# A change to a kernel

A Trainium2 kernel in raw Bass. Each change is traced through the code before it is run; then its result is given, and at the end why.

## The inputs

From the reference program:

~~~python
D_MODEL = 1024
BATCH = 1
SEQ = 256
DEPTH = 2
FOURIER_WIDTH = D_MODEL // 2
FOURIER_GROUPS = 4
CONV_WIDTH = D_MODEL // 2
CONV_KERNEL = 31
HEAD_DIM = 64
N_Q_HEADS = D_MODEL // HEAD_DIM
N_KV_HEADS = N_Q_HEADS // 4
WINDOW = 128
BLOCK = 128
ROPE_THETA = 10000.0
N_EXPERTS = 16
EXPERT_FF = D_MODEL
CAPACITY_FACTOR = 2
EPS = 1e-6
N_EVEN = (DEPTH + 1) // 2
N_ODD = DEPTH // 2
F32 = jnp.float32
D_FF = 2816
Q_BLOCK = 128
N_BRANCH = 3
SB_HEADS = 8
SB_HD = 64
MLA_HEADS = 8
MLA_NOPE = 64
MLA_ROPE = 32
MLA_V = 64
MLA_Q_LORA = 256
MLA_KV_LORA = 128
NSA_HEADS = 8
NSA_GROUPS = 2
NSA_REP = NSA_HEADS // NSA_GROUPS
NSA_HD = 64
CMP_LEN = 32
CMP_STRIDE = 16
CMP_HIDDEN = 128
SLC_LEN = 64
SLC_TOPK = 16
SLC_Q_CHUNK = 64
WIN = 512
FORCE_SCORE = 1e3
NEG_INF = -1e30
SB_W = SB_HEADS * SB_HD
NSA_KV_W = NSA_GROUPS * NSA_HD
N_IN = sum(IN_SIZES)
_drawn_inputs = setup_inputs
def setup_inputs(seed=0):
    out = dict(first_inputs(seed))
    for name, value in second_inputs(seed + 1).items():
        if name != "x":
            out[name + "_2"] = value
    return out
def setup_inputs(seed=0):
    import zlib
    import numpy as np
    out = dict(_drawn_inputs(seed))
    spreads = {}
    factors = {'mix_norm_g': 7.908,
     'ffn_norm_g': 4.654,
     'conv_b': 5.565,
     'conv_ln_g': 8.0,
     'conv_ln_b': 8.0,
     'attn_sink': 8.0,
     'router_b': 8.0,
     'mla_q_norm_2': 8.0,
     'mla_kv_norm_2': 5.108,
     'mla_qk_gain_q_2': 8.0,
     'mla_qk_gain_k_2': 8.0,
     'nsa_q_gain_2': 8.0,
     'nsa_k_gain_2': 8.0}
    for name, (base, spread) in spreads.items():
        noise = np.random.default_rng([zlib.crc32(name.encode()), seed]).standard_normal(out[name].shape)
        drawn = base * np.exp(spread * noise) if base else spread * noise
        out[name] = __import__('jax').numpy.asarray(drawn.astype(out[name].dtype))
    for name, factor in factors.items():
        out[name] = (out[name] * factor).astype(out[name].dtype)
    return out
~~~

## The kernel

This version passes the check below. Parts that the changes do not touch are left out, as marked.

~~~python
import itertools
import math
import numpy as np
import concourse.bass as bass
from concourse import mybir
from concourse.alu_op_type import AluOpType as ALU
F32 = mybir.dt.float32
I32 = mybir.dt.int32
F32R = mybir.dt.float32r
ACT = mybir.ActivationFunctionType
AX = mybir.AxisListType
P = 128
S = 256
TT = S // P
D = 1024
KT = D // P
EPS = 1e-6
NEG = -1e30
N_EXP, CAP = 16, 32
GRP = P // CAP
N_GRP = N_EXP // GRP
# ... lines 22 to 26 left out
CMP_N = (S - 32) // 16 + 1
# ... lines 28 to 34 stand in the diff
ROPE_STEPS = 6
# ... lines 36 to 38 left out
class Event:
    def __init__(self, nc, name, keys):
        self.name, self.sem, self.n = name, nc.alloc_semaphore("s_" + name), 0
        self.place = {key if type(key) is tuple else (key,): i + 1 for i, key in enumerate(keys)}
    def at(self, *key):
        key = key[0] if len(key) == 1 and type(key[0]) is tuple else key
        return self.sem, self.place[key]
    def inc(self, *key):
        key = key[0] if len(key) == 1 and type(key[0]) is tuple else key
        self.n += 1
        assert self.place[key] == self.n, (self.name, key, self.place[key], self.n)
        return self.sem, 1
class Line:
    def __init__(self, nc, name):
        self.sem, self.n, self.now = nc.alloc_semaphore("s_own_" + name), 0, None
    def own(self):
        self.n += 1
        self.now = (self.sem, self.n)
        return self.sem, 1
    def ev(self, event, *key):
        step = event.inc(*key)
        self.now = event.at(*key)
        return step
def keys(*dims):
    return list(itertools.product(*[range(d) if type(d) is int else d for d in dims]))
def run(steps):
    for _ in steps:
        pass
# ... lines 67 to 83 left out
def constants():
# ... lines 85 to 100 left out
    c["strict"] = np.concatenate([strict, np.ones((P, P)), strict], 1)
# ... lines 102 to 108 stand in the diff
    c["cos64"], c["sin64"] = _tiles(cos), _tiles(sin)
    cos, sin = _rope(np.arange(S), 16)
    c["cos32"], c["sin32"] = _tiles(cos), _tiles(sin)
    ends = np.arange(16) * 16 + 31
# ... lines 113 to 124 left out
COLS = [("c", 8), ("mix_norm_g", 16), ("ffn_norm_g", 16), ("ada_b", 96), ("conv_w", 124), ("conv_b", 4),
        ("conv_ln_g", 4), ("conv_ln_b", 4), ("ffn1_norm_2", 16), ("mix_norm_2", 16), ("ffn2_norm_2", 16),
        ("mla_q_norm_2", 4), ("mla_kv_norm_2", 2), ("cmp_pos_k_2", 64), ("cmp_pos_v_2", 64)]
ROWS = [("attn_sink", 16), ("router_b", 32), ("mla_qk_gain_q_2", 192), ("mla_qk_gain_k_2", 192),
        ("nsa_q_gain_2", 128), ("nsa_k_gain_2", 128)]
def _offsets(parts):
    out, at = {}, 0
# ... lines 132 to 150 left out
    return np.ascontiguousarray(np.concatenate([np.asarray(x[n]).reshape(1, k) for n, k in ROWS], 1))
def build(nc, A, consts, n_col, n_row):
    T, V, C, G, Y = nc.tensor, nc.vector, nc.scalar, nc.gpsimd, nc.sync
    def sb(name, *shape, dt=F32):
        return nc.alloc_sbuf_tensor(name, [P, *shape], dt)
# ... lines 156 to 161 stand in the diff
    gates_b = [sb(f"gate_b{n}", D) for n in range(2)]
    mods = [sb(f"mod_cols{n}", 16) for n in range(2)]
    mods_ahead = sb("mods_ahead", 24)
    gain_col = sb("gain_col", 8)
    cond = sb("cond", KT, 32)
    stat = sb("stat", 64)
    off, at = {}, 0
# ... lines 169 to 172 left out
    col_off, _ = _offsets(COLS)
    row_off, _ = _offsets(ROWS)
# ... lines 175 to 178 left out
    arena_at = -(-nc.sbuf_base // 32) * 32
# ... lines 180 to 186 stand in the diff
        a, n = off[name]
        return const_sb[:, a:a + n]
# ... lines 189 to 191 left out
    def row(name, a=0, n=None):
        o, full = row_off[name]
        return row_sb[:, o + a:o + a + (n or full - a)]
    def shaped(v, shape):
        names = "abcd"[:len(shape)]
        if len(shape) == 1:
            return v
        return v.rearrange(f"p ({' '.join(names)}) -> p {' '.join(names)}", **dict(zip(names, shape[:-1])))
    class Room:
        def __init__(self, plain, rounded, size, at=0):
            self.plain, self.rounded, self.size, self.top = plain, rounded, size, at
        def take(self, *shape, rounded=False):
            a, n = self.top, int(np.prod(shape))
            self.top += n
            assert self.top <= self.size, self.top
            return shaped((self.rounded if rounded else self.plain)[:, a:a + n], shape)
# ... lines 208 to 213 left out
    def wide(ap, n):
        return ap.unsqueeze(1).broadcast_to([ap.shape[0], n, ap.shape[1]])
    def deep(ap, n):
        return ap.unsqueeze(2).broadcast_to([ap.shape[0], ap.shape[1], n])
# ... lines 218 to 243 left out
    at_.bufs = [(r.take(4, S), r.take(2, 4, P), r.take(32)) for _ in range(2)]
# ... lines 245 to 259 stand in the diff
    moe = [moe_space(0), moe_space(1)]
    r, a = lent_from(0), arena_from(0)
    ff = Space()
    cut_bufs[("ff", 0)] = [(r.take(SLOT, rounded=True), r.take(SLOT, rounded=True)) for _ in range(2)]
    ff.hT_high = r.take(KT, S, rounded=True)
    ff.silu, ff.hid = r.take(S), r.take(2, S)
# ... lines 266 to 291 left out
    mx.bufs = [(r.take(4, S), r.take(2, 4, P), r.take(32)) for _ in range(2)]
# ... lines 293 to 302 left out
    mx.E, mx.pT = a.take(8, 32), a.take(8, P)
# ... lines 304 to 311 left out
    E.inputs = nc.alloc_semaphore("s_inputs")
    E.cond_a = Event(nc, "cond_silu", keys(1))
    E.cond_v = Event(nc, "cond", ["zero", 0])
    E.mod_half = Event(nc, "mod_products", keys(4, 6, 2))
    E.mod_part = Event(nc, "mod_parts", keys(4, 6))
    E.mod_cols = Event(nc, "mod_columns", [(m, c) for m in range(4) for c in range(2 if m == 2 else 1)])
    E.mod_biased = Event(nc, "mod_biased", [(m, c) for m in range(4) for c in range(2 if m == 2 else 1)])
    E.mod_gate = Event(nc, "mod_gate", [(m, n) for m in (0, 1, 3) for n in range(2)])
# ... lines 320 to 326 stand in the diff
    E.hT_act = Event(nc, "hT_act", [(u, k) for u in range(4) for k in range(KT) if u in split_shift or k % 2])
    E.hT_high = Event(nc, "hT_high", [(u, k) for u in range(11) if u in split_shift + split_gain for k in range(KT)])
    E.hT_dve = Event(nc, "hT_dve", [(u, k) for u in range(11) if u != 4 for k in range(KT) if u not in routed or k % 2 == 0])
# ... lines 330 to 332 left out
    E.cut_high, E.cut_low = Event(nc, "cut_high", pieces), Event(nc, "cut_low", pieces)
    final = {(st, c, n - 1) for st, c, n in stages if st != "mi"} | {("mo", c, p) for c in range(2) for p in (1, 3, 5)}
    products = {"fc": 6, "at": 6, "ff": FT, "mi": 9, "mo": 0}
    E.cut_used = Event(nc, "cut_multiplied", [(st, c, p) for st, c, n in stages for p in range(products[st], n)
                                              if (st, c, p) not in final])
    E.rows = Event(nc, "rows_product", [(st, c, p, b) for st, c, n in stages for p in range(n) if (st, c, p) in final
                                        for b in range(4)])
    E.fc_pe = Event(nc, "fc_pe", [("in", n) for n in range(12)] + [("ch", g) for g in range(4)] +
                    [("seq", g) for g in range(4)] + [("mean", 0), ("var", 0)])
    E.fc_act = Event(nc, "fc_act", [("sig", n) for n in range(4)] + [("uf", n) for n in range(4)] +
                     [("mid", g) for g in range(4)] + [("yf", g) for g in range(4)] + [("std", 0)] +
                     [(s, n) for n in range(4) for s in ("silu", "yc")])
    E.fc_dve = Event(nc, "fc_dve", [(s, 2 * h + n) for h in range(2) for s in ("uv", "glu") for n in range(2)] +
                     [("tap", n) for n in range(4 * CONV_K)] + [("yf", g) for g in range(4)] +
                     [("cen", 0), ("sq", 0), ("var", 0), ("norm", 0)] + [("yc", n) for n in range(4)])
    E.zeroed = Event(nc, "pool_zeroed", ["glu", ("TB", 0), ("TB", 1)])
    E.qkv = Event(nc, "qkv", keys(6))
    E.at_dve = Event(nc, "at_dve", ["ang", "abs", ("raw", 0), ("raw", 1), ("raw", 2), "roped"])
    E.at_act = Event(nc, "at_act", ["sin", "cos"])
# ... lines 352 to 367 stand in the diff
    E.hid_high, E.hid_low = Event(nc, "ffn_hid_high", keys(4, FT)), Event(nc, "ffn_hid_low", keys(4, FT))
# ... lines 369 to 371 left out
    E.score = Event(nc, "score", keys(n_unit))
    E.masked = Event(nc, "masked", keys(n_unit))
    E.neg_max = Event(nc, "neg_max", keys(n_unit))
    E.expd = Event(nc, "exp", keys(n_unit))
    E.probs = Event(nc, "probs", keys(n_unit))
    E.turned, E.probs_T = Event(nc, "probs_turned", unit_parts), Event(nc, "probs_T", unit_parts)
    E.pv = Event(nc, "pv", keys(n_unit))
    E.o_out = Event(nc, "o_out", keys(n_unit))
    E.mi_pe = Event(nc, "mi_pe", keys(2, [("f", n) for n in range(10)] + [("t", n) for n in range(4)] + ["gates"]))
    E.mi_act = Event(nc, "mi_act", keys(2, [("f", n) for n in range(1, 10, 2)] + [("t", n) for n in range(2)] + ["gates"]))
    E.mi_dve = Event(nc, "mi_dve", keys(2, [("f", n) for n in range(0, 10, 2)] + [("t", n) for n in range(2)]))
    E.fill = Event(nc, "fill", keys(2, 8, TT, 2))
    E.filled = Event(nc, "filled", keys(2, 8, TT))
    E.sb_z, E.sb_o = Event(nc, "sb_z", keys(2, 4)), Event(nc, "sb_o", keys(2, 4))
    E.sb_pe = Event(nc, "sb_pe", [(l, s, n) for l in range(2) for s, n in
                                  [("z", 0)] + [(s, m) for n in range(4) for s, m in (("suffix", n), ("z", n + 1), ("pv", n)) if m < 4]])
    E.sb_ln, E.sb_w = Event(nc, "sb_ln", keys(2, 4)), Event(nc, "sb_w", keys(2, 4))
    E.sb_sp, E.sb_add = Event(nc, "sb_softplus", keys(2, 4)), Event(nc, "sb_add", keys(2, 4))
    E.ml_pe = Event(nc, "mla_pe", keys(2, [("c", k) for k in range(3)] + [("q", n) for n in range(4)] +
                                       [("kv", n) for n in range(4)] + [("qT", h) for h in range(8)] + [("kT", h) for h in range(8)]))
    E.ml_act = Event(nc, "mla_act", keys(2, ["sqrt"] + [("v", n) for n in range(4)] + ["q_sqrt"] +
                                         [("qT", h) for h in range(1, 8, 2)] + ["k_sqrt"] + [("kT", h) for h in range(1, 8, 2)]))
    E.ml_dve = Event(nc, "mla_dve", keys(2, ["var", "low", ("c", 0), ("c", 1), ("c", 2)] + [("q", n) for n in range(4)] +
                                         [("k", n) for n in range(4)] + ["q_var", "q"] + [("qT", h) for h in range(0, 8, 2)] +
                                         ["k_var", "k"] + [("kT", h) for h in range(0, 8, 2)]))
    E.cm_pe = Event(nc, "cmp_pe", keys(2, [(s, c) for c in range(2) for s in ("h0", "h1", "turn", "out")] + ["kcT"]))
    E.cm_act = Event(nc, "cmp_act", keys(2, [("gelu", 0), ("gelu", 1), "sqrt"]))
    E.cm_dve = Event(nc, "cmp_dve", keys(2, [(s, c) for c in range(2) for s in ("TB", "hT", "out")] + ["var", "dup", "kcT"]))
# ... lines 400 to 438 left out
    def sync_program():
        turn, landed, owner = [0, N_SLOT], [0] * N_SLOT, [None] * N_SLOT
        def load(name, freed, *pieces):
            n = turn[0]
            turn[0] = (n + 1) % turn[1]
            if owner[n] is not None:
                Y.wait_ge(*owner[n])
            for view, src in pieces:
                Y.dma_start(view(ring_sb[:, n, :]), src).then_inc(slot_sem[n], 16)
                landed[n] += 16
            owner[n] = freed
            got[name] = (ring_sb[:, n, :], slot_sem[n], landed[n])
# ... lines 451 to 534 left out
        for i in range(6):
            piece("at", 0, i, half_chunk(A["attn_w_qkv"][0], i % 2, i // 2 * 512, 512))
        modulation(3, 0, 12)
        gate_bias(3)
        for i in range(4):
            piece("at", 0, 6 + i, rows_piece(A["attn_w_out"][0], 2 * i, 2))
# ... lines 541 to 553 stand in the diff
        def mm(out, lhsT, rhs, start, stop, **kw):
            return T.matmul(out, lhsT, rhs, start=start, stop=stop, **kw)
        def tp(out, in_):
            k = in_.shape[0]
            return T.transpose(out, in_, ident[0:k, 0:k])
# ... lines 559 to 687 left out
        def experts(layer, ahead):
            m, u = moe[layer], norm_of_moe[layer]
            to_hT(u)
            slot, *landed = got["router", layer]
# ... lines 692 to 736 stand in the diff
                    for kk in range(2):
                        k = kp * 2 + kk
                        for n in range(2):
                            for j, (slot, *landed) in enumerate(slots):
                                if kk + n == 0:
                                    T.wait_ge(*landed)
                                i = mm(psum[32 * j:32 * j + 32, banks[n], :], lhs[:, k, 32 * j:32 * j + 32],
                                       slot[:, kk * D + n * 512:kk * D + (n + 1) * 512], k == 0, k == KT - 1,
                                       tile_position=(0, 32 * j))
                                if kk + n == 2:
                                    i.then_inc(*E.moe_mm.inc(layer, g, mat, kp, j))
# ... lines 748 to 759 stand in the diff
                        i = tp(psum[:, 4 + n, (k % 4) * P:(k % 4 + 1) * P], m.hid[:, k * P:(k + 1) * P])
# ... lines 761 to 770 stand in the diff
# ... lines 771 to 779 left out
            def back(u, n):
                probs, PT, _ = bufs[n % 2]
# ... lines 782 to 1155 left out
    def scalar_program():
        def af(out, a, f, **kw):
            return C.activation(out, a, f, **kw)
# ... lines 1159 to 1173 left out
        def modulation(m, banks):
            part, b0 = part_of[m], banks
            for n in range(6):
# ... lines 1177 to 1182 left out
                af(part[:, n, :], psum[:, b0[n % 2], :], ACT.Copy).then_inc(*act.ev(E.mod_part, m, n))
# ... lines 1184 to 1186 left out
            for n in range(2):
                C.wait_ge(*E.mod_gate.at(m, n))
# ... lines 1189 to 1195 stand in the diff
            C.wait_ge(*E.norm_dve.at(u, "r"))
            af(xn[:, 0, :], x[:, 0, :], ACT.Copy, scale=stat[:, 4:5]).then_inc(*act.ev(E.norm_act, u, "x0"))
        def shifted_hT(u, mod_cols):
            high = mix_parts[0]
            for k in range(KT):
                C.wait_ge(*E.hT_pe.at(u, k))
                af(hT[:, k, :], psum[:, k % 4, 0:S], ACT.Identity, scale=gain_col[:, k:k + 1],
                   bias=mod_cols[:, k:k + 1]).then_inc(*act.ev(E.hT_act, u, k))
# ... lines 1204 to 1209 left out
        def fourier(ahead):
# ... lines 1211 to 1240 left out
            for ch in range(4):
                af(fc.conv[:, ch, :], fc.conv2[:, ch, :], ACT.Silu, scale=col("conv_ln_g", ch, 1),
                   bias=col("conv_ln_b", ch, 1)).then_inc(*act.ev(E.fc_act, ("silu", ch)))
# ... lines 1244 to 1249 left out
        def experts(layer, ahead):
            m, u = moe[layer], norm_of_moe[layer]
            normalise(u)
            for k in range(1, KT, 2):
                C.wait_ge(*E.hT_pe.at(u, k))
# ... lines 1255 to 1275 stand in the diff
                    C.wait_ge(*E.moe_dve.at(layer, g - 1, ("hid", 1)))
                C.wait_ge(*E.moe_mm.at(layer, g, "gate", 3, 3))
# ... lines 1278 to 1285 stand in the diff
                w = u["keys"] * P
# ... lines 1287 to 1292 left out
            def back(u, n):
                PT = bufs[n % 2][1]
# ... lines 1295 to 1503 left out
    def vector_program():
        def tt(out, a, b, op):
            return V.tensor_tensor(out, a, b, op)
        def ts(out, a, s1, s2=None, op0=ALU.mult, op1=None):
            if op1 is None:
                return V.tensor_scalar(out, a, s1, None, op0)
            return V.tensor_scalar(out, a, s1, s2, op0, op1)
        def stt(out, a, s, b, op0, op1):
            return V.scalar_tensor_tensor(out, a, s, b, op0, op1)
        def cp(out, a):
            return V.tensor_copy(out, a)
        def red(out, a, op):
            return V.tensor_reduce(out, a, AX.X, op)
        def alone(instruction):
            instruction.then_inc(*dve.own())
            V.wait_ge(*dve.now)
# ... lines 1520 to 1535 left out
        def modulation(m, banks):
# ... lines 1537 to 1546 left out
# ... lines 1547 to 1553 stand in the diff
            V.wait_ge(*E.norm_act.at(u, "sq"))
            ts(stat[:, 2:4], stat[:, 0:2], 1.0 / D, EPS, ALU.mult, ALU.add).then_inc(*dve.ev(E.norm_dve, u, "mean"))
            V.wait_ge(*E.norm_act.at(u, "sqrt"))
            V.reciprocal(stat[:, 4:6], stat[:, 2:4]).then_inc(*dve.ev(E.norm_dve, u, "r"))
            V.wait_ge(*dve.now)
            ts(xn[:, 1, :], x[:, 1, :], stat[:, 5:6]).then_inc(*dve.ev(E.norm_dve, u, "x1"))
# ... lines 1560 to 1568 left out
        def scaled_hT(u, high, low, scale):
            for k in range(KT):
# ... lines 1571 to 1574 left out
                stt(low[:, k, :], psum[:, k % 4, 0:S], s1, high[:, k, :].bitcast(F32), ALU.mult, ALU.subtract).then_inc(
                    *dve.ev(E.hT_dve, u, k))
        def add_gated(st, which, u):
            V.wait_ge(*E.gate_out.at(which, 1))
            for t in range(TT):
                for n in range(2):
                    half = slice(n * 512, (n + 1) * 512)
# ... lines 1582 to 1588 stand in the diff
            gain(0, "mix_norm_g", mods[0], (0, 0))
# ... lines 1590 to 1647 left out
        def experts(layer, ahead):
            m, u = moe[layer], norm_of_moe[layer]
            E16 = slice(0, N_EXP)
            gain(layer, "ffn_norm_g", mods[1], (2 * layer + 1, 0))
            normalise(u)
            for k in range(0, KT, 2):
# ... lines 1654 to 1744 stand in the diff
# ... lines 1745 to 1747 left out
                own = probs[:, :, 0:w]
# ... lines 1749 to 1751 left out
                stt(own, ps, u["scale"], wide(u["mask"], 4), ALU.mult, ALU.add).then_inc(*dve.ev(E.masked, base + n))
# ... lines 1753 to 1852 left out
        def swiglu(call, norm, layer):
# ... lines 1854 to 1859 left out
            for f in range(FT):
# ... lines 1861 to 1864 left out
                tt(ff.hid[:, f % 2, :], psum[:, b, S:2 * S], ff.silu, ALU.mult).then_inc(*dve.ev(E.hid, call, f))
                V.wait_ge(*E.hid_high.at(call, f))
                tt(ff.hid_low[:, f, :], ff.hid[:, f % 2, :], ff.hid_high[:, f, :].bitcast(F32), ALU.subtract).then_inc(
                    *dve.ev(E.hid_low, call, f))
                next(pieces)
            for _ in range(FT // 2 - 1):
                next(pieces)
            for b in range(4):
# ... lines 1873 to 1879 stand in the diff
            V.wait_ge(*dve.now)
            alone(tt(tmp, v, v, ALU.mult))
            yield
            alone(red(sums, t4, ALU.add))
            ts(sums, sums, 1.0 / width, EPS, ALU.mult, ALU.add).then_inc(*dve.ev(*var))
# ... lines 1885 to 2053 left out
        def mixer(l):
# ... lines 2055 to 2087 left out
            for br in range(3):
# ... lines 2089 to 2091 left out
                for t in range(TT):
                    for n in range(2):
                        b = 4 * (br % 2) + 2 * t + n
                        ys, half = mx.y[:, t, n * 512:(n + 1) * 512], slice(n * 512, (n + 1) * 512)
# ... lines 2096 to 2098 left out
                        else:
                            alone(tt(mx.prod[:, n, :], mx.merge[:, br, t, half], psum[:, b, :], ALU.mult))
                            tt(ys, ys, mx.prod[:, n, :], ALU.add).then_inc(*dve.ev(E.merged, l, br, 2 * t + n))
            for k in range(KT):
                V.wait_ge(*E.yT_high.at(l, k))
                tt(mx.yT_low[:, k, :], psum[:, 4 + k % 4, 0:S], mx.yT_high[:, k, :].bitcast(F32), ALU.subtract).then_inc(
                    *dve.ev(E.yT_low, l, k))
            run(pieces)
            for b in range(4):
# ... lines 2108 to 2114 stand in the diff
        cp(cond[:, :, :], deep(stat[:, 0:8], 32)).then_inc(*dve.ev(E.cond_v, 0))
        run(modulation(0, [0, 1]))
        ahead = modulation(2, [6, 7])
        fourier(ahead)
# ... lines 2119 to 2122 left out
        slot, *landed = got["final_norm"]
# ... lines 2124 to 2131 stand in the diff
            swiglu(2 * layer + 1, "ffn2_norm_2", layer)
# ... lines 2133 to 2155 left out
def declare(nc, arrays):
    A = {}
    for n, a in arrays.items():
        A[n] = nc.dram_tensor("in_" + n, a.shape, mybir.dt.from_np(a.dtype), kind="ExternalInput").ap()
    A["out"] = nc.dram_tensor("out_dram", (1, S, D), F32, kind="ExternalOutput").ap()
    return A
# ... lines 2162 to 2168 stand in the diff
    r = run_bass_kernel_spmd(nc, [{"in_" + n: a for n, a in arrays.items()}], core_ids=[0])
    return r.results[0]["out_dram"]
~~~

## The check

Each version is built for the chip and then run in the instruction-level simulator with its race detector on. The run must end, and the outputs must be finite and agree with the reference within bounds. A version can fail by a data race, a semaphore race, a deadlock, NaN or inf, wrong values, a read of memory that it has not written, or a refusal by the build. The simulator fills memory that was never written with NaN and refuses most reads of bytes that still belong to an earlier tile. The race detector takes semaphore waits and drains, with what follows from them, as order. Queue order serves between TensorE's matmuls and transposes, except in the row-tile case below; on another engine it does not order a compute instruction's write after an earlier compute instruction's read, whatever the distance. It also counts as data races, when nothing orders them, two engines on one PSUM bank and 32-partition quadrant, reads included; two matmuls from different row tiles of one tiling mode into one bank and quadrant; and two Pool instructions in which different Q7 cores both read or both write the same 16 partitions, the cores being counted from each operand's start partition. A wait on an engine's compute instruction covers its earlier compute instructions. Most reads of SBUF or PSUM bytes last written under another tensor's name are refused, padding included.

## Change 1, to the kernel above

~~~diff
--- before.py
+++ after.py
@@ -28,7 +28,7 @@
 C_SBQ, C_SBK, C_SBV, C_CQ, C_CKV, C_KR = 0, 512, 1024, 1536, 1792, 1920
 C_NQ, C_CK, C_CV, C_SK, C_SV, C_WK, C_WV, C_GATE, C_MERGE = 1952, 2464, 2592, 2720, 2848, 2976, 3104, 3232, 3256
 SLOT = 2048
-N_SLOT = 12
+N_SLOT = 13
 LENT = 6
 CONV_STEPS = (4, 3)
 ROUTER_STEPS = (5, 2, 1)
@@ -102,7 +102,7 @@
     c["strict_add"] = np.concatenate([np.where(strict, 0.0, NEG), np.zeros((P, P)), np.where(strict, 0.0, NEG)], 1)
     c["mean"] = np.full((P, P), 1.0 / CONV_CH)
     c["pick"] = np.repeat((i % 32 == 0).astype(np.float32)[:, None], P, 1)
-    c["iota"] = np.repeat(np.arange(CAP)[None, :], P, 0)
+    c["iota"] = np.repeat(np.arange(1, CAP + 1)[None, :], P, 0)
     inv = (np.float32(10000.0) ** (-np.arange(0, HD, 2, dtype=np.float32) / np.float32(HD))).astype(np.float32)
     c["inv"] = np.repeat(inv[None, :], P, 0)
     cos, sin = _rope(np.arange(S), 32)
@@ -156,6 +156,7 @@
     ring_at = -(-nc.sbuf_base // 32) * 32
     ring_sb = sb("ring", N_SLOT, SLOT)
     x = sb("x", TT, D)
+    xn_at = -(-nc.sbuf_base // 32) * 32
     xn = sb("xn", TT, D)
     hT_at = -(-nc.sbuf_base // 32) * 32
     hT = sb("hT", KT, S)
@@ -180,7 +181,7 @@
     arena = sb("arena", ARENA)
     psum = nc.alloc_psum_tensor("psum", [P, 8, 512], F32)
     arena_r = nc.alloc_sbuf_tensor_at("arena_r", [P, ARENA], F32R, offset=arena_at)
-    hT_r = nc.alloc_sbuf_tensor_at("hT_r", [P, TT, D], F32R, offset=hT_at)
+    xn_r = nc.alloc_sbuf_tensor_at("xn_r", [P, TT, D], F32R, offset=xn_at)
     lent_r = nc.alloc_sbuf_tensor_at("lent_r", [P, LENT * SLOT], F32R, offset=ring_at + (N_SLOT - LENT) * SLOT * 4)
     lent_f = ring_sb[:, N_SLOT - LENT:, :].rearrange("p n c -> p (n c)")
     def K(name):
@@ -245,15 +246,14 @@
     def moe_space(layer):
         m = Space()
         r = arena_from(6 * 512 if layer == 0 else 0)
-        m.xg, m.y = r.take(N_GRP + 1, KT, P), r.take(D)
-        m.xn_high = shaped(arena_r[:, r.top:r.top + TT * D], (TT, D))
-        m.xn_low = hT_r[:, :, :]
-        m.stage, m.hid, m.hidT = r.take(KT, P), r.take(D), r.take(KT, P)
+        m.xg, m.y = r.take(N_GRP, KT, P), r.take(D)
+        m.xn_high, m.xn_low = r.take(TT, D, rounded=True), xn_r[:, :, :]
+        m.hid, m.hidT = r.take(D), r.take(KT, P)
         m.gated = m.hid
         m.slotT, m.work, m.work2, m.affT = (m.y[:, n * S:(n + 1) * S] for n in range(4))
         m.aff = r.take(TT, N_EXP)
         m.sel_r = r.take(TT, N_EXP, CAP, rounded=True)
-        m.ret, m.ret_now = r.take(N_GRP + 1, S), r.take(S)
+        m.ret = r.take(N_GRP, S)
         m.slot_tok = r.take(TT, N_EXP)
         m.sel_gated = m.hidT.rearrange("p (t a) c -> p t (a c)", t=TT)
         return m
@@ -320,7 +320,7 @@
     E.gate_out = Event(nc, "gate_rows", [(m, n) for m in (0, 1, 2, 3) for n in range(2)])
     E.spread_v, E.spread_p = Event(nc, "spread_wide", keys(1)), Event(nc, "spread_products", keys(1))
     split_shift, split_gain, whole_hT, routed = (0, 2), (5, 6, 7, 8, 9, 10), (6, 9), (1, 3)
-    E.x_new = Event(nc, "x_new", keys(11))
+    E.x_new = Event(nc, "x_new", keys(11, TT))
     E.norm_act = Event(nc, "norm_act", keys(11, ("sq", "sqrt", "x0")))
     E.norm_dve = Event(nc, "norm_dve", keys(11, ("mean", "r", "x1")))
     E.hT_pe = Event(nc, "hT_turned", [(u, k) for u in range(11) if u != 4 for k in range(KT)])
@@ -352,16 +352,20 @@
     E.at_turn = Event(nc, "at_turned", keys(12))
     E.at_even, E.at_odd = Event(nc, "at_even", keys(6)), Event(nc, "at_odd", keys(6))
     E.at_o_high, E.at_o_low = Event(nc, "at_o_high", keys(1)), Event(nc, "at_o_low", keys(1))
-    E.rt_pe = Event(nc, "router_pe", keys(2, ["logits", "aff", "slots"] + [("gather", k) for k in range(4)] + ["ret"] +
-                                          [("gather", k) for k in range(4, 8)]))
-    E.rt_dve = Event(nc, "router_dve", keys(2, ["max", ("xn_low", 0), ("xn_low", 1), "aff", "slots", "slot_tok", "sel",
-                                                "gated", ("xg", 0), ("xg", 2), "ret", ("xg", 4), ("xg", 6), "stage"]))
-    E.rt_act = Event(nc, "router_act", keys(2, ["exp", ("xn_high", 0), ("xn_high", 1)] + [("xg", k) for k in (1, 3, 5, 7)]))
+    E.rt_pe = Event(nc, "router_pe", keys(2, ["logits", "turn", "aff", "slots"] + [("first", n) for n in range(4)] + ["ret"] +
+                                          [("gather", k) for k in range(KT)]))
+    E.rt_dve = Event(nc, "router_dve", keys(2, [("xn_low", 0), ("xn_low", 1), "logits", "max", "aff", "slots", "slot_tok", "sel0",
+                                                "sel"] + [("first", n) for n in (0, 2)] + ["gated", "ret"] +
+                                            [("xg", k) for k in (0, 2, 4, 6)]))
+    E.rt_act = Event(nc, "router_act", keys(2, [("xn_high", 0), ("xn_high", 1), "exp"] + [("first", n) for n in (1, 3)] +
+                                            [("xg", k) for k in (1, 3, 5, 7)]))
     E.moe_mm = Event(nc, "moe_products", keys(2, N_GRP, ("gate", "up", "down"), KT // 2, GRP))
     E.moe_pe = Event(nc, "moe_pe", keys(2, N_GRP, [("turn", 0), ("turn", 1), ("back", 0), ("back", 1), ("back", 2), ("back", 3)]))
-    E.moe_act = Event(nc, "moe_act", keys(2, N_GRP, [("silu", 0), ("silu", 1), ("y", 0)]))
-    E.moe_dve = Event(nc, "moe_dve", keys(2, N_GRP, ["stage", ("hid", 0), ("hidT", 0), ("hid", 1), ("hidT", 1), ("y", 1),
-                                                     ("back", 0), ("back", 1), ("back", 2), ("back", 3), "ret"]))
+    E.moe_act = Event(nc, "moe_act", keys(2, N_GRP, [("silu", 0), ("silu", 1)]))
+    last = [(N_GRP - 1, ("back", 1)), (N_GRP - 1, ("back", 3))]
+    E.moe_dve = Event(nc, "moe_dve", [
+        key for key in keys(2, N_GRP, [("hid", 0), ("hidT", 0), ("hid", 1), ("hidT", 1), ("y", 0), ("y", 1),
+                                       ("back", 0), ("back", 1), ("back", 2), ("back", 3)]) if key[1:] not in last])
     E.up = Event(nc, "ffn_up", keys(4, FT))
     E.silu = Event(nc, "ffn_silu", keys(4, FT))
     E.hid = Event(nc, "ffn_hid", keys(4, FT))
@@ -541,13 +545,13 @@
         take_back(E.rows.at("at", 0, 9, 3))
         router(1)
         experts(1)
-        load("final_norm", E.x_new.at(4), (lambda s: s[:, 0:D], A["final_norm_g"].partition_broadcast(P)))
+        load("final_norm", E.x_new.at(4, 1), (lambda s: s[:, 0:D], A["final_norm_g"].partition_broadcast(P)))
         lend()
         for layer in range(2):
             swiglu(2 * layer, A["ffn1_wi_2"][layer], A["ffn1_wo_2"][layer])
             mixer(layer)
             swiglu(2 * layer + 1, A["ffn2_wi_2"][layer], A["ffn2_wo_2"][layer])
-        Y.wait_ge(*E.x_new.at(10))
+        Y.wait_ge(*E.x_new.at(10, 1))
         Y.dma_start(A["out"].rearrange("a (t p) d -> p (a t) d", p=P), x[:, :, :]).then_inc(E.stored, 16)
         Y.wait_ge(E.stored, 16)
     def tensor_program():
@@ -692,45 +696,52 @@
             T.wait_ge(*landed)
             T.wait_ge(*E.hT_act.at(u, 7))
             T.wait_ge(*E.hT_dve.at(u, 6))
+            for k in range(KT):
+                i = mm(psum[0:N_EXP, 0, 0:S], slot[:, k * 16:(k + 1) * 16], hT[:, k, :], k == 0, k == KT - 1)
+            i.then_inc(*E.rt_pe.inc(layer, "logits"))
+            next(ahead, None)
+            T.wait_ge(*E.rt_dve.at(layer, "logits"))
             for t in range(TT):
-                for k in range(KT):
-                    i = mm(psum[:, 0, t * 16:t * 16 + 16], hT[:, k, t * P:(t + 1) * P], slot[:, k * 16:(k + 1) * 16],
-                           k == 0, k == KT - 1)
-            i.then_inc(*E.rt_pe.inc(layer, "logits"))
-            for t in range(TT):
-                next(ahead, None)
+                i = tp(psum[:, 1, t * 16:t * 16 + 16], m.work[0:N_EXP, t * P:(t + 1) * P])
+            i.then_inc(*E.rt_pe.inc(layer, "turn"))
+            next(ahead, None)
             T.wait_ge(*E.rt_dve.at(layer, "aff"))
             for t in range(TT):
-                i = tp(psum[0:N_EXP, 1, t * P:(t + 1) * P], m.aff[:, t, :])
+                i = tp(psum[0:N_EXP, 2, t * P:(t + 1) * P], m.aff[:, t, :])
             i.then_inc(*E.rt_pe.inc(layer, "aff"))
             for _ in range(ROUTER_STEPS[0]):
                 next(ahead, None)
             T.wait_ge(*E.rt_dve.at(layer, "slots"))
             for t in range(TT):
-                i = tp(psum[:, 2, t * 16:t * 16 + 16], m.slotT[0:N_EXP, t * P:(t + 1) * P])
+                i = tp(psum[:, 3, t * 16:t * 16 + 16], m.slotT[0:N_EXP, t * P:(t + 1) * P])
             i.then_inc(*E.rt_pe.inc(layer, "slots"))
             for _ in range(ROUTER_STEPS[1]):
                 next(ahead, None)
-            T.wait_ge(*E.rt_dve.at(layer, "sel"))
             sel = m.sel_r.rearrange("p t e c -> p t (e c)")
-            for k in range(KT):
-                b = k % 4
-                if k >= KT - ROUTER_STEPS[2]:
-                    next(ahead, None)
-                if k == 4:
-                    T.wait_ge(*E.rt_dve.at(layer, "gated"))
-                    for g in range(N_GRP):
-                        for t in range(TT):
-                            at = (g % 2) * S + t * P
-                            i = tp(psum[:, 4 + g // 2, at:at + P], m.sel_gated[:, t, g * P:(g + 1) * P])
-                    i.then_inc(*E.rt_pe.inc(layer, "ret"))
-                if k >= 4:
-                    T.wait_ge(*(E.rt_act.at(layer, ("xg", k - 4)) if k % 2 else E.rt_dve.at(layer, ("xg", k - 4))))
+            def gather(out, k, cols):
                 for t in range(TT):
-                    mm(psum[:, b, :], m.xn_high[:, t, k * P:(k + 1) * P], sel[:, t, :], t == 0, False)
-                    i = mm(psum[:, b, :], m.xn_low[:, t, k * P:(k + 1) * P], sel[:, t, :], False, t == TT - 1)
-                i.then_inc(*E.rt_pe.inc(layer, ("gather", k)))
+                    mm(out, m.xn_high[:, t, k * P:(k + 1) * P], sel[:, t, cols], t == 0, False)
+                    i = mm(out, m.xn_low[:, t, k * P:(k + 1) * P], sel[:, t, cols], False, t == TT - 1)
+                return i
+            T.wait_ge(*E.rt_dve.at(layer, "sel0"))
+            for n in range(4):
+                for j in range(2):
+                    i = gather(psum[:, 2 + n, j * P:(j + 1) * P], n + 4 * j, slice(0, P))
+                i.then_inc(*E.rt_pe.inc(layer, ("first", n)))
             run(ahead)
+            def other_rows():
+                T.wait_ge(*E.rt_dve.at(layer, "gated"))
+                for g in range(N_GRP):
+                    for t in range(TT):
+                        at = (g % 2) * S + t * P
+                        i = tp(psum[:, 2 + g // 2, at:at + P], m.sel_gated[:, t, g * P:(g + 1) * P])
+                i.then_inc(*E.rt_pe.inc(layer, "ret"))
+                T.wait_ge(*E.rt_dve.at(layer, "sel"))
+                for k in range(KT):
+                    if k >= 4:
+                        T.wait_ge(*(E.rt_act.at(layer, ("xg", k - 4)) if k % 2 else E.rt_dve.at(layer, ("xg", k - 4))))
+                    gather(psum[:, 4 + k % 4, 0:3 * P], k, slice(P, GRP * P)).then_inc(*E.rt_pe.inc(layer, ("gather", k)))
+                T.wait_ge(*E.rt_dve.at(layer, "ret"))
             def matrix(g, mat, lhs, banks):
                 for kp in range(KT // 2):
                     slots = [got["moe", layer, g, mat, kp, j] for j in range(GRP)]
@@ -748,12 +759,16 @@
             for g in range(N_GRP):
                 if g:
                     T.wait_ge(*E.moe_dve.at(layer, g - 1, ("back", 3)))
-                    T.wait_ge(*E.moe_dve.at(layer, g - 1, "stage"))
                 else:
+                    T.wait_ge(*E.rt_act.at(layer, ("first", 3)))
+                    T.wait_ge(*E.rt_dve.at(layer, ("first", 2)))
+                if g == 1:
                     T.wait_ge(*E.rt_act.at(layer, ("xg", 7)))
-                    T.wait_ge(*E.rt_dve.at(layer, "stage"))
-                matrix(g, "gate", m.stage, (0, 1))
-                matrix(g, "up", m.stage, (2, 3))
+                    T.wait_ge(*E.rt_dve.at(layer, ("xg", 6)))
+                matrix(g, "gate", m.xg[:, g], (0, 1))
+                if g == 0:
+                    other_rows()
+                matrix(g, "up", m.xg[:, g], (2, 3))
                 for n in range(2):
                     T.wait_ge(*E.moe_dve.at(layer, g, ("hid", n)))
                     for k in range(4 * n, 4 * n + 4):
@@ -761,10 +776,9 @@
                     i.then_inc(*E.moe_pe.inc(layer, g, ("turn", n)))
                 T.wait_ge(*E.moe_dve.at(layer, g, ("hidT", 1)))
                 matrix(g, "down", m.hidT, (6, 7))
-                T.wait_ge(*E.moe_act.at(layer, g, ("y", 0)))
-                T.wait_ge(*E.moe_dve.at(layer, g, ("y", 1)))
                 for b in range(4):
-                    mm(psum[:, b, :], m.ret_now[:, b // 2 * P:(b // 2 + 1) * P], m.y[:, (b % 2) * 512:(b % 2 + 1) * 512],
+                    T.wait_ge(*E.moe_dve.at(layer, g, ("y", b % 2)))
+                    mm(psum[:, b, :], m.ret[:, g, b // 2 * P:(b // 2 + 1) * P], m.y[:, (b % 2) * 512:(b % 2 + 1) * 512],
                        True, True).then_inc(*E.moe_pe.inc(layer, g, ("back", b)))
         def attention(units, base, score_banks=((0, 1), (2, 3)), turn_banks=(4, 5), out_bank=6, bufs=None):
             turned = {}
@@ -1189,7 +1203,7 @@
                 af(gates_b[m % 2][:, n * 512:(n + 1) * 512], psum[:, b0[1], :], ACT.Copy).then_inc(*act.ev(E.gate_out, m, n))
         def normalise(u):
             if u:
-                C.wait_ge(*E.x_new.at(u - 1))
+                C.wait_ge(*E.x_new.at(u - 1, 0))
             af(xn[:, 0, :], x[:, 0, :], ACT.Square, accum_out=stat[:, 0:1]).then_inc(*act.ev(E.norm_act, u, "sq"))
             C.wait_ge(*E.norm_dve.at(u, "mean"))
             af(stat[:, 2:4], stat[:, 2:4], ACT.Sqrt).then_inc(*act.ev(E.norm_act, u, "sqrt"))
@@ -1255,21 +1269,20 @@
                 C.wait_ge(*E.norm_dve.at(u, "r"))
                 af(hT[:, k, :], psum[:, k % 4, 0:S], ACT.Identity, scale=gain_col[:, k:k + 1],
                    bias=mods[1][:, k:k + 1]).then_inc(*act.ev(E.hT_act, u, k))
+            for t in range(TT):
+                C.wait_ge(*(E.norm_act.at(u, "x0") if t == 0 else E.norm_dve.at(u, "x1")))
+                af(m.xn_high[:, t, :], xn[:, t, :], ACT.Copy).then_inc(*act.ev(E.rt_act, layer, ("xn_high", t)))
+            next(ahead, None)
             C.wait_ge(*E.rt_dve.at(layer, "max"))
             af(m.aff, m.aff, ACT.Exp).then_inc(*act.ev(E.rt_act, layer, "exp"))
-            for t in range(TT):
+            for _ in range(1 + ROUTER_STEPS[0] + ROUTER_STEPS[1]):
                 next(ahead, None)
-                C.wait_ge(*(E.norm_act.at(u, "x0") if t == 0 else E.norm_dve.at(u, "x1")))
-                af(m.xn_high[:, t, :], xn[:, t, :], ACT.Copy).then_inc(*act.ev(E.rt_act, layer, ("xn_high", t)))
-            for _ in range(ROUTER_STEPS[0] + ROUTER_STEPS[1]):
-                next(ahead, None)
-            for k in range(KT):
-                if k >= KT - ROUTER_STEPS[2]:
-                    next(ahead, None)
-                if k % 2:
-                    C.wait_ge(*E.rt_pe.at(layer, ("gather", k)))
-                    af(m.xg[:, 0:N_GRP, k, :], psum[:, k % 4, :].rearrange("p (g c) -> p g c", g=N_GRP), ACT.Identity,
-                       scale=gain_col[:, k:k + 1], bias=mods[1][:, k:k + 1]).then_inc(*act.ev(E.rt_act, layer, ("xg", k)))
+            for n in (1, 3):
+                C.wait_ge(*E.rt_pe.at(layer, ("first", n)))
+                for j, k in enumerate((n, n + 4)):
+                    i = af(m.xg[:, 0, k, :], psum[:, 2 + n, j * P:(j + 1) * P], ACT.Identity, scale=gain_col[:, k:k + 1],
+                           bias=mods[1][:, k:k + 1])
+                i.then_inc(*act.ev(E.rt_act, layer, ("first", n)))
             run(ahead)
             for g in range(N_GRP):
                 if g:
@@ -1278,8 +1291,11 @@
                 for n in range(2):
                     half = slice(n * 512, (n + 1) * 512)
                     af(m.gated[:, half], psum[:, n, :], ACT.Silu).then_inc(*act.ev(E.moe_act, layer, g, ("silu", n)))
-                C.wait_ge(*E.moe_mm.at(layer, g, "down", 3, 3))
-                af(m.y[:, 0:512], psum[:, 6, :], ACT.Copy).then_inc(*act.ev(E.moe_act, layer, g, ("y", 0)))
+                if g == 0:
+                    for k in range(1, KT, 2):
+                        C.wait_ge(*E.rt_pe.at(layer, ("gather", k)))
+                        af(m.xg[:, 1:N_GRP, k, :], psum[:, 4 + k % 4, 0:3 * P].rearrange("p (g c) -> p g c", g=3), ACT.Identity,
+                           scale=gain_col[:, k:k + 1], bias=mods[1][:, k:k + 1]).then_inc(*act.ev(E.rt_act, layer, ("xg", k)))
         def attention(units, base, score_banks=((0, 1), (2, 3)), turn_banks=(4, 5), out_bank=6, bufs=None):
             def front(u, n):
                 probs, _, st = bufs[n % 2]
@@ -1547,7 +1563,7 @@
             yield
         def normalise(u):
             if u:
-                V.wait_ge(*E.x_new.at(u - 1))
+                V.wait_ge(*E.x_new.at(u - 1, 1))
             V.tensor_tensor_reduce(out=xn[:, 1, :], in0=x[:, 1, :], in1=x[:, 1, :], scale=1.0, scalar=0.0,
                                    op0=ALU.mult, op1=ALU.add, accum_out=stat[:, 1:2]).then_inc(*dve.own())
             V.wait_ge(*dve.now)
@@ -1582,7 +1598,7 @@
                     V.wait_ge(*E.rows.at(st, 0, 9, 2 * t + n))
                     tt(xn[:, t, half], psum[:, 2 * t + n, :], gates_b[0][:, half], ALU.mult).then_inc(*dve.own())
                 V.wait_ge(*dve.now)
-                tt(x[:, t, :], x[:, t, :], xn[:, t, :], ALU.add).then_inc(*(dve.ev(E.x_new, u - 1) if t else dve.own()))
+                tt(x[:, t, :], x[:, t, :], xn[:, t, :], ALU.add).then_inc(*dve.ev(E.x_new, u - 1, t))
         def fourier(ahead):
             high, low = mix_parts
             mod = modulation(1, [6, 7])
@@ -1654,91 +1670,90 @@
                 V.wait_ge(*E.hT_pe.at(u, k))
                 ts(hT[:, k, :], psum[:, k % 4, 0:S], gain_col[:, k:k + 1], mods[1][:, k:k + 1], ALU.mult, ALU.add).then_inc(
                     *dve.ev(E.hT_dve, u, k))
-            V.wait_ge(*E.rt_pe.at(layer, "logits"))
-            alone(tt(m.aff, psum[:, 0, 0:32].rearrange("p (t e) -> p t e", t=TT), wide(row("router_b", layer * 16, 16), TT), ALU.add))
-            alone(red(stat[:, 8:10], m.aff, ALU.max))
-            tt(m.aff, m.aff, deep(stat[:, 8:10], N_EXP), ALU.subtract).then_inc(*dve.ev(E.rt_dve, layer, "max"))
+            V.wait_ge(*E.hT_pe.at(u, KT - 1))
             for t in range(TT):
-                next(ahead, None)
                 V.wait_ge(*E.rt_act.at(layer, ("xn_high", t)))
                 tt(m.xn_low[:, t, :], xn[:, t, :], m.xn_high[:, t, :].bitcast(F32), ALU.subtract).then_inc(
                     *dve.ev(E.rt_dve, layer, ("xn_low", t)))
+            V.wait_ge(*E.rt_pe.at(layer, "logits"))
+            cp(m.work[E16, :], psum[E16, 0, 0:S]).then_inc(*dve.ev(E.rt_dve, layer, "logits"))
+            next(ahead, None)
+            V.memset(m.work2[E16, :], 0.0)
+            V.wait_ge(*E.rt_pe.at(layer, "turn"))
+            alone(tt(m.aff, psum[:, 1, 0:32].rearrange("p (t e) -> p t e", t=TT), wide(row("router_b", layer * 16, 16), TT), ALU.add))
+            alone(red(stat[:, 8:10], m.aff, ALU.max))
+            tt(m.aff, m.aff, deep(stat[:, 8:10], N_EXP), ALU.subtract).then_inc(*dve.ev(E.rt_dve, layer, "max"))
+            next(ahead, None)
             V.wait_ge(*E.rt_act.at(layer, "exp"))
             alone(red(stat[:, 10:12], m.aff, ALU.add))
             alone(V.reciprocal(stat[:, 12:14], stat[:, 10:12]))
             tt(m.aff, m.aff, deep(stat[:, 12:14], N_EXP), ALU.mult).then_inc(*dve.ev(E.rt_dve, layer, "aff"))
             V.wait_ge(*E.rt_pe.at(layer, "aff"))
-            alone(cp(m.affT[E16, :], psum[E16, 1, 0:S]))
+            alone(cp(m.affT[E16, :], psum[E16, 2, 0:S]))
             for _ in range(ROUTER_STEPS[0]):
                 next(ahead, None)
-            alone(cp(m.work[E16, :], m.affT[E16, :]))
-            bufs = [m.work, m.work2]
+            bufs = [m.affT, m.work, m.slotT, m.work, m.slotT]
             for r in range(CAP // 8):
-                a, b = bufs[r % 2], bufs[(r + 1) % 2]
+                a, b = bufs[r], bufs[r + 1]
                 top8 = stat[E16, 16 + 8 * r:24 + 8 * r]
                 alone(V.max(top8, a[E16, :]))
                 alone(V.match_replace(b[E16, :], top8, a[E16, :], -1.0))
-            alone(ts(m.work[E16, :], m.work[E16, :], 0.0, op0=ALU.is_lt))
-            alone(V.memset(m.work2[E16, :], 0.0))
+            alone(ts(m.work[E16, :], m.slotT[E16, :], 0.0, op0=ALU.is_lt))
             alone(V.tensor_tensor_scan(m.slotT[E16, :], m.work[E16, :], m.work2[E16, :], 0.0, ALU.add, ALU.add))
-            alone(tt(m.slotT[E16, :], m.slotT[E16, :], m.work[E16, :], ALU.mult))
-            ts(m.slotT[E16, :], m.slotT[E16, :], -1.0, op0=ALU.add).then_inc(*dve.ev(E.rt_dve, layer, "slots"))
+            tt(m.slotT[E16, :], m.slotT[E16, :], m.work[E16, :], ALU.mult).then_inc(*dve.ev(E.rt_dve, layer, "slots"))
             V.wait_ge(*E.rt_pe.at(layer, "slots"))
-            cp(m.slot_tok, psum[:, 2, 0:32].rearrange("p (t e) -> p t e", t=TT)).then_inc(*dve.ev(E.rt_dve, layer, "slot_tok"))
+            cp(m.slot_tok, psum[:, 3, 0:32].rearrange("p (t e) -> p t e", t=TT)).then_inc(*dve.ev(E.rt_dve, layer, "slot_tok"))
             for _ in range(ROUTER_STEPS[1]):
                 next(ahead, None)
             V.wait_ge(*dve.now)
-            for t in range(TT):
-                i = tt(m.sel_r[:, t], deep(m.slot_tok[:, t, :], CAP), wide(K("iota"), N_EXP), ALU.is_equal)
-            i.then_inc(*dve.ev(E.rt_dve, layer, "sel"))
-            V.wait_ge(*dve.now)
+            for name, es in (("sel0", slice(0, GRP)), ("sel", slice(GRP, N_EXP))):
+                for t in range(TT):
+                    i = tt(m.sel_r[:, t, es], deep(m.slot_tok[:, t, es], CAP), wide(K("iota"), es.stop - es.start), ALU.is_equal)
+                i.then_inc(*dve.ev(E.rt_dve, layer, name))
+            for n in (0, 2):
+                V.wait_ge(*E.rt_pe.at(layer, ("first", n)))
+                for j, k in enumerate((n, n + 4)):
+                    i = ts(m.xg[:, 0, k, :], psum[:, 2 + n, j * P:(j + 1) * P], gain_col[:, k:k + 1], mods[1][:, k:k + 1],
+                           ALU.mult, ALU.add)
+                i.then_inc(*dve.ev(E.rt_dve, layer, ("first", n)))
+            run(ahead)
+            V.wait_ge(*E.rt_dve.at(layer, "sel"))
             for t in range(TT):
                 i = tt(m.sel_gated[:, t].rearrange("p (e c) -> p e c", e=N_EXP), m.sel_r[:, t].bitcast(F32), deep(m.aff[:, t, :], CAP),
                        ALU.mult)
             i.then_inc(*dve.ev(E.rt_dve, layer, "gated"))
-            for k in range(KT):
-                if k >= KT - ROUTER_STEPS[2]:
-                    next(ahead, None)
-                if k == 4:
-                    V.wait_ge(*E.rt_pe.at(layer, "ret"))
-                    for h in range(2):
-                        i = cp(m.ret[:, 2 * h:2 * h + 2, :], psum[:, 4 + h, :].rearrange("p (g s) -> p g s", g=2))
-                        if h == 0:
-                            alone(i)
-                            alone(cp(m.ret_now, m.ret[:, 0, :]))
-                    i.then_inc(*dve.ev(E.rt_dve, layer, "ret"))
-                if k % 2 == 0:
-                    V.wait_ge(*E.rt_pe.at(layer, ("gather", k)))
-                    ts(m.xg[:, 0:N_GRP, k, :], psum[:, k % 4, :].rearrange("p (g c) -> p g c", g=N_GRP), gain_col[:, k:k + 1],
-                       mods[1][:, k:k + 1], ALU.mult, ALU.add).then_inc(*dve.ev(E.rt_dve, layer, ("xg", k)))
-            run(ahead)
-            V.wait_ge(*E.rt_act.at(layer, ("xg", 7)))
-            V.wait_ge(*dve.now)
-            cp(m.stage, m.xg[:, 0]).then_inc(*dve.ev(E.rt_dve, layer, "stage"))
+            V.wait_ge(*E.rt_pe.at(layer, "ret"))
+            for h in range(2):
+                i = cp(m.ret[:, 2 * h:2 * h + 2, :], psum[:, 2 + h, :].rearrange("p (g s) -> p g s", g=2))
+            i.then_inc(*dve.ev(E.rt_dve, layer, "ret"))
+            for k in range(0, KT, 2):
+                V.wait_ge(*E.rt_pe.at(layer, ("gather", k)))
+                ts(m.xg[:, 1:N_GRP, k, :], psum[:, 4 + k % 4, 0:3 * P].rearrange("p (g c) -> p g c", g=3), gain_col[:, k:k + 1],
+                   mods[1][:, k:k + 1], ALU.mult, ALU.add).then_inc(*dve.ev(E.rt_dve, layer, ("xg", k)))
             which = 2 * layer + 1
             V.wait_ge(*E.gate_out.at(which, 1))
             for g in range(N_GRP):
-                V.wait_ge(*E.moe_mm.at(layer, g, "up", 3, 3))
-                cp(m.stage, m.xg[:, min(g + 1, N_GRP - 1)]).then_inc(*dve.ev(E.moe_dve, layer, g, "stage"))
                 for n in range(2):
                     half = slice(n * 512, (n + 1) * 512)
+                    if n == 0:
+                        V.wait_ge(*E.moe_mm.at(layer, g, "up", 3, 3))
                     V.wait_ge(*E.moe_act.at(layer, g, ("silu", n)))
                     tt(m.hid[:, half], psum[:, 2 + n, :], m.gated[:, half], ALU.mult).then_inc(*dve.ev(E.moe_dve, layer, g, ("hid", n)))
                     V.wait_ge(*E.moe_pe.at(layer, g, ("turn", n)))
                     cp(m.hidT[:, 4 * n:4 * n + 4, :], psum[:, 4 + n, :].rearrange("p (k c) -> p k c", k=4)).then_inc(
                         *dve.ev(E.moe_dve, layer, g, ("hidT", n)))
                 V.wait_ge(*E.moe_mm.at(layer, g, "down", 3, 3))
-                cp(m.y[:, 512:D], psum[:, 7, :]).then_inc(*dve.ev(E.moe_dve, layer, g, ("y", 1)))
-                for t in range(TT):
-                    for n in range(2):
-                        half = slice(n * 512, (n + 1) * 512)
-                        V.wait_ge(*E.moe_pe.at(layer, g, ("back", 2 * t + n)))
-                        tt(xn[:, t, half], psum[:, 2 * t + n, :], gates_b[1][:, half], ALU.mult).then_inc(
-                            *dve.ev(E.moe_dve, layer, g, ("back", 2 * t + n)))
-                    V.wait_ge(*dve.now)
-                    tt(x[:, t, :], x[:, t, :], xn[:, t, :], ALU.add).then_inc(
-                        *(dve.ev(E.x_new, norm_of_moe[layer]) if g == N_GRP - 1 and t else dve.own()))
-                cp(m.ret_now, m.ret[:, min(g + 1, N_GRP - 1)]).then_inc(*dve.ev(E.moe_dve, layer, g, "ret"))
+                for n in range(2):
+                    half = slice(n * 512, (n + 1) * 512)
+                    tt(m.y[:, half], psum[:, 6 + n, :], gates_b[1][:, half], ALU.mult).then_inc(*dve.ev(E.moe_dve, layer, g, ("y", n)))
+                for b in range(4):
+                    xs = x[:, b // 2, (b % 2) * 512:(b % 2 + 1) * 512]
+                    V.wait_ge(*E.moe_pe.at(layer, g, ("back", b)))
+                    i = tt(xs, psum[:, b, :], xs, ALU.add)
+                    if g == N_GRP - 1 and b % 2:
+                        i.then_inc(*dve.ev(E.x_new, u, b // 2))
+                    else:
+                        i.then_inc(*dve.ev(E.moe_dve, layer, g, ("back", b)))
         def attention(units, base, score_banks=((0, 1), (2, 3)), turn_banks=(4, 5), out_bank=6, bufs=None):
             def front(u, n):
                 probs, _, st = bufs[n % 2]
@@ -1873,7 +1888,8 @@
                 V.wait_ge(*E.rows.at("ff", call, 32, b))
                 xs = x[:, b // 2, (b % 2) * 512:(b % 2 + 1) * 512]
                 i = stt(xs, psum[:, b, :], 0.5, xs, ALU.mult, ALU.add)
-            i.then_inc(*dve.ev(E.x_new, u))
+                if b % 2:
+                    i.then_inc(*dve.ev(E.x_new, u, b // 2))
         def head_norm(v, heads, width, g, sums, tmp, var, sqrt):
             v4 = v.rearrange("p t (h d) -> p t h d", d=width)
             t4 = tmp.rearrange("p t (h d) -> p t h d", d=width)
@@ -2108,7 +2124,8 @@
                 V.wait_ge(*E.rows.at("mo", l, 9, b))
                 xs = x[:, b // 2, (b % 2) * 512:(b % 2 + 1) * 512]
                 i = tt(xs, psum[:, b, :], xs, ALU.add)
-            i.then_inc(*dve.ev(E.x_new, u))
+                if b % 2:
+                    i.then_inc(*dve.ev(E.x_new, u, b // 2))
         V.wait_ge(E.inputs, 80)
         V.memset(stat[:, :], 0.0).then_inc(*dve.ev(E.cond_v, "zero"))
         V.wait_ge(*E.cond_a.at(0))
@@ -2124,8 +2141,8 @@
         V.wait_ge(*landed)
         V.wait_ge(*E.norm_act.at(4, "x0"))
         V.wait_ge(*E.norm_dve.at(4, "x1"))
-        tt(x[:, 0, :], xn[:, 0, :], slot[:, 0:D], ALU.mult)
-        tt(x[:, 1, :], xn[:, 1, :], slot[:, 0:D], ALU.mult).then_inc(*dve.ev(E.x_new, 4))
+        for t in range(TT):
+            tt(x[:, t, :], xn[:, t, :], slot[:, 0:D], ALU.mult).then_inc(*dve.ev(E.x_new, 4, t))
         for layer in range(2):
             swiglu(2 * layer, "ffn1_norm_2", layer)
             mixer(layer)
@@ -2162,7 +2179,7 @@
 def kernel(**inputs):
     import concourse.bacc as bacc
     from concourse.bass_utils import run_bass_kernel_spmd
-    nc = bacc.Bacc("TRN2", target_bir_lowering=False, num_devices=1)
+    nc = bacc.Bacc("TRN2", target_bir_lowering=False, num_devices=1, dynamic_dma_scratch_size=1024)
     arrays, consts = layout(inputs)
     A = declare(nc, arrays)
     build(nc, A, consts, arrays["cols"].shape[1], arrays["rows"].shape[1])
~~~

### Trace

1. Hunks in order.
- `N_SLOT` 12 to 13: ring, lent offsets.
- `iota` becomes 1..32.
- `xn_at` and `xn_r` replace `hT_r`.
- `moe_space`: no `stage`, no `ret_now`; `xg` has 4 groups; `xn_high` has its own room; `xn_low` lies on xn.
- `x_new` keyed (u, t). `rt_*`, `moe_act` and `moe_dve` relisted.
- Sync and normalise wait on halves of `x_new`.
- PE router: logits transposed (bank 0), turned (1), aff (2), slots (3); group 0 gathered into banks 2-5; `other_rows` uses banks 2, 3 and 4-7 after gate of group 0.
- ACT: `xn_high` earlier, `first` 1 and 3, odd `xg` after group 0's silu.
- DVE: new router order, gate folded into `y`, x updated from banks 0-3.
- DMA scratch 1024.

2. Does the expert arena still fit? In words: 4096 + 1024 + 2048 + 1024 + 1024 + 32 + 1024 + 1024 + 32 = 11328. The old layout took 5120 + 1024 + 3072 + 32 + 1024 + 1280 + 256 + 32 = 11840, with the same start. It fits. The ring adds 8 KiB per partition while the scratch argument shrinks; the whole SBUF total cannot be formed from the printed lines.

3. Do increments match the event lists?
- `rt_dve`: xn_low 0, 1, logits, max, aff, slots, slot_tok, sel0, sel, first 0, 2, gated, ret, xg 0, 2, 4, 6. The DVE code emits exactly this.
- `rt_act`: xn_high 0, 1, exp, first 1, 3, xg 1, 3, 5, 7; matches.
- `rt_pe`: logits, turn, aff, slots, first 0-3, ret, gather 0-7; matches.
- `moe_dve`, group 3: back 0, then `x_new(u, 0)`, back 2, then `x_new(u, 1)`. The filter drops (3, back 1) and (3, back 3), which agrees. Nobody waits on those two: PE waits back 3 of g-1 only, at most group 2.

4. Is `xn_low` on xn safe? DVE waits `hT_pe.at(u, KT - 1)`, so the transposes have read xn, and `xn_high` t, so ACT has read it. The subtraction is element for element in place. PE reads it as `xn_r`, the name that wrote it, and waits `sel0`, later on DVE. The next norm writes xn before reading it.

5. Does ACT's earlier start in `normalise` hurt? It waits `x_new.at(u - 1, 0)`, the increment on b = 1 or t = 0, which covers the writes of `x[:, 0, :]`. DVE may still be writing `x[:, 1, :]`, a disjoint half. The PE transposes need `r`, which DVE issues after the second half.

6. Router values. Rounds go affT to work, work to slotT, slotT to work, work to slotT; `is_lt` reads slotT, where the last round ended. `work2` is zeroed before, outside those buffers, and several completed waits on DVE's own later instructions lie between it and the scan. Slots come out 1..32 with 0 for unchosen, and iota 1..32 matches no 0. Right.

7. `first` gathers: n = 0 writes bank 2 (k = 0, then k = 4), n = 3 bank 5. The second group's start clears the bank's bits, not data, and the first group is closed by then. Banks 2 and 3 held aff and slots, which DVE copied before `sel0`. Even n is read by DVE, odd n by ACT. PE waits `rt_act first 3` and `rt_dve first 2` before gate of group 0. Banks 0 and 1 were read only by earlier DVE instructions.

8. `other_rows`. `ret` transposes go to banks 2 and 3, whose `first` readers are done. Gather k = 0..3 goes to banks 4, 5, 6, 7; k = 4 waits DVE xg 0, k = 5 waits ACT xg 1, k = 6 waits DVE xg 2, k = 7 waits ACT xg 3. The last wait is `T.wait_ge(*E.rt_dve.at(layer, "ret"))`, for banks 2 and 3. Banks 6 and 7 may have served `ahead`; that body is left out, so no claim rests on it.
Can it hang? ACT's silu needs only gate of group 0, which precedes `other_rows`, and ACT then serves the odd xg. DVE's `ret` precedes its xg. It runs on.

9. After `other_rows`, who still reads banks 4-7? DVE xg 4 (bank 4) and xg 6 (bank 6); ACT xg 5 (bank 5) and xg 7 (bank 7). PE goes on in group 0: `up` in banks 2, 3; then wait hid 0, transposes to bank 4; wait hid 1, transposes to bank 5 by `tp(psum[:, 4 + n, ...])`; wait hidT 1, `down` in banks 6, 7.
- Bank 4: hid 0 follows xg 4 on DVE, so the wait covers it. Bank 6 likewise, through xg 6.
- Bank 5: is ACT's xg 5 before PE's turn 1? PE's ACT waits so far reach xg 3. Hid 1 comes from DVE, which waits `moe_mm up`, `moe_act silu 0` and `silu 1`, `moe_pe turn 0`, and `gate_out`. ACT issues silu 1 before any xg:
`af(m.gated[:, half], ...)` and only then `C.wait_ge(*E.rt_pe.at(layer, ("gather", k)))`.
So silu 1 says nothing about xg 5. The DVE waits in its own xg loop are on `gather` from PE, again not ACT.
- The only wait on xg 7 is `T.wait_ge(*E.rt_act.at(layer, ("xg", 7)))` under `if g == 1`, a whole group later.
The read of bank 5 by xg 5 is thus unordered with PE's writes of turn 1, all partitions, same bank. The Trainium skill's PSUM page says that TensorE and ScalarE on one bank and quadrant collide, whatever the addresses.

10. Bank 7 repeats the fault: `down` with banks (6, 7) follows hidT 1, which depends on turn 1 and DVE only; xg 7 on ACT is unordered. Could the weights' `landed` waits close either? Those come from DMA slots; the freeing events for the expert pieces stand in left-out lines, and the ACT xg increments appear in no printed wait but those named. Timing usually favours ACT, since the 64 `up` matmuls lie between, but time is no order for the detector.

11. The rest, briefly. Groups 1-3 read `m.xg[:, g]` after both xg waits. `y` is overwritten only after back 3 of the previous group. Back b waits y, which follows hid and thereby silu, so banks 0-3 are free. The x updates across groups are ordered through `moe_pe back` of the next group, which follows PE's wait on back 3. A wait on hid 1 of g-1 guards `gated`, and gate of g follows the turns in PE order.

12. Weighing: values, counts and progress hold. The finding is the missing order between ACT's xg 5 and xg 7 reads of banks 5 and 7 and PE's group 0 turn and `down`. It exists on every schedule in layer 0 as a missing wait. The forecast is a data race on PSUM, first at bank 5. The unformed space total is the lesser risk.

Verdict before the run: it fails with a data race (chance of passing: 8 in 100).

### Result

The version failed with a data race.

~~~text
PsumBankConflict: PSUM bank conflict (core 0): PE WRITE(psum) and the earlier Activation READ(psum) both use PSUM bank 5, partitions 0-31, and nothing orders them: the earlier instruction is Activation instruction #97 and engine PE is only synchronized with Activation instructions through #96.
Prior Instruction I-13871 : ACT Activation wait:S[s_router_pe]>=15 out=[dt.float32@arena_set+4736:[[15076, 128], [1024, 3], [1, 128]]] in=[dt.float32@psum_set+2560:[[4096, 128], [1, 384]], dt.float32@mod_cols1_set+5:[[16, 128], [1, 1]], dt.float32@gain_col_set+5:[[8, 128], [1, 1]], 0] func=ActivationFunctionType.Identity  update:S[s_router_act]++1
Current Instruction I-2528 :  PE Matmult wait:S[s_moe_dve]>=3 out=[dt.float32@psum_set+2560:[[4096, 128], [1, 128]]] in=[dt.float32@const_sb_set:[[3776, 128], [1, 128]], dt.float32@arena_set+10752:[[15076, 128], [1, 128]]] start_tensor_calc=True stop_tensor_calc=True is_transpose=True tile_size=(128, 128) tile_position=(0, 0) 
~~~

## Trying a fix

Steps 9 and 10 found it: Activation #97 is xg 5 (`s_router_pe` >= 15), I-2528 the group 0 turn 1 transpose (`s_moe_dve` >= 3). PE needs ACT's ("xg", 7) before those turns; that one wait covers bank 5 and step 10's bank 7.

~~~diff
--- before.py
+++ after.py
@@ -770,4 +770,6 @@
                     other_rows()
                 matrix(g, "up", m.xg[:, g], (2, 3))
+                if g == 0:
+                    T.wait_ge(*E.rt_act.at(layer, ("xg", 7)))
                 for n in range(2):
                     T.wait_ge(*E.moe_dve.at(layer, g, ("hid", n)))
~~~

ACT issues xg 5 before xg 7, so both reads end before PE writes bank 5 in turn 1 or bank 7 in `down`. Banks 4 and 6 stay ordered through hid 0. No deadlock arises: xg 7 needs only gate of group 0 and gather 7, both issued earlier on PE. Event counts and space are unchanged. The remaining risk is a fault after this point, in layer 1 or in the left-out lines around the two-part `x_new`, which weighs little. Chance of passing: 87 in 100.

The patched version passed the check.

The run confirms that the added wait orders PE after ACT's xg 5 and xg 7 in both layers; the patched version was not run on a chip. It cures the fault and keeps `up` free to overlap those reads. It gives up overlap between turn 0 and ACT's reads, though only turn 1 writes bank 5. The wait on `("xg", 7)` under `if g == 1` is now redundant.

## Why change 1 failed

The deciding rule, in the message and on the PSUM page of the Trainium skill: two engines on one bank and quadrant need an order, reads included. The turn line stands in the original kernel too. There the `else` branch waited `("xg", 7)` before group 0's gate. The page says the chip raises `PSUM_COLLISION` on overlap. The 64 `up` matmuls lie between the two accesses but give no order; whether they overlap on a chip was not run.

The trace in hindsight. Steps 9 and 10 decided it, and their findings on xg 5 and xg 7 hold.

Step 7 is false in `Banks 0 and 1 were read only by earlier DVE instructions`. ACT read bank 1 for `hT` at k = 1 and 5, through `psum[:, k % 4, 0:S]`. `T.wait_ge(*E.hT_act.at(u, 7))` protects that bank, so the conclusion stands.

The result settles step 10's doubt about the `landed` waits for bank 5; they give no order there. The bank 7 conflict was not reported. In the patched version the wait on xg 7 before group 0's turns closes it. Step 8 set left-out lines aside for banks 6 and 7, and no run reported a conflict there.

To carry over. When work that fills or reads PSUM is moved, list each reader of each bank by engine and check that PE's next write to that bank is ordered after that engine's last read of it. A wait on that read or on a later compute instruction of the same engine does this, and so does a chain of waits through another engine; a wait on an earlier instruction does not.
